# A change to a kernel

A Trainium2 kernel in Tile. Each change is traced through the code before it is run; then its result is given, and at the end why.

## The inputs

From the reference program:

~~~python
D_MODEL = 1024
BATCH = 1
SEQ = 1024
DEPTH = 1
DEC_BATCH = 1
DEC_SEQ = 32
PAST_LEN = 512
CHUNK = 64
HEAD_DIM = 64
ATT_WIDTH = D_MODEL // 2
N_HEADS = ATT_WIDTH // HEAD_DIM
N_KV_HEADS = N_HEADS // 2
GQA_GROUP = N_HEADS // N_KV_HEADS
ROT_DIM = HEAD_DIM // 4
ROPE_THETA = 500000.0
IDX_HEADS = 8
IDX_DIM = 64
TOPK_MAX = 256
RWKV_WIDTH = D_MODEL - ATT_WIDTH
RWKV_HEADS = RWKV_WIDTH // HEAD_DIM
W_LORA = 32
A_LORA = 32
G_LORA = 96
SHIFT_WIDTH = 3 * RWKV_WIDTH + W_LORA + A_LORA + G_LORA
PROJ_WIDTH = N_HEADS * HEAD_DIM + 2 * N_KV_HEADS * HEAD_DIM + IDX_HEADS * IDX_DIM + IDX_DIM + IDX_HEADS + SHIFT_WIDTH
D_FF = 4 * D_MODEL
NORM_EPS = 1e-6
GN_EPS = 64e-5
L2_EPS = 1e-12
kernel_name = 'hybrid_dsa_rwkv7_stream_step'
_drawn_inputs = setup_inputs
def setup_inputs(seed: int = 0) -> dict:
    key = jax.random.key(seed)
    ks = iter(jax.random.split(key, 40))
    def nrm(shape, scale):
        return jax.random.normal(next(ks), shape, jnp.float32) * scale
    L = DEPTH
    return {
        'x_prompt': nrm((BATCH, SEQ, D_MODEL), 1.0),
        'x_sample': nrm((DEC_BATCH, DEC_SEQ, D_MODEL), 1.0),
        'cache_k': nrm((L, DEC_BATCH, PAST_LEN, N_KV_HEADS, HEAD_DIM), 1.0),
        'cache_v': nrm((L, DEC_BATCH, PAST_LEN, N_KV_HEADS, HEAD_DIM), 1.0),
        'cache_kidx': nrm((L, DEC_BATCH, PAST_LEN, IDX_DIM), 1.0),
        'state_wkv': nrm((L, DEC_BATCH, RWKV_HEADS, HEAD_DIM, HEAD_DIM), 0.3),
        'state_shift': nrm((L, DEC_BATCH, 1, SHIFT_WIDTH), 1.0),
        'norm_mix': 1.0 + nrm((L, D_MODEL), 0.02),
        'w_in': nrm((L, D_MODEL, PROJ_WIDTH), D_MODEL ** -0.5),
        'q_gain': 1.0 + nrm((L, HEAD_DIM), 0.02),
        'k_gain': 1.0 + nrm((L, HEAD_DIM), 0.02),
        'kidx_ln_g': 1.0 + nrm((L, IDX_DIM), 0.02),
        'kidx_ln_b': nrm((L, IDX_DIM), 0.02),
        'mu_shift': jax.random.uniform(next(ks), (L, SHIFT_WIDTH), jnp.float32),
        'w0': nrm((L, RWKV_WIDTH), 0.5),
        'w2': nrm((L, W_LORA, RWKV_WIDTH), 0.5 * W_LORA ** -0.5),
        'a0': nrm((L, RWKV_WIDTH), 0.1),
        'a2': nrm((L, A_LORA, RWKV_WIDTH), 0.5 * A_LORA ** -0.5),
        'g2': nrm((L, G_LORA, RWKV_WIDTH), G_LORA ** -0.5),
        'k_k': 0.85 + nrm((L, RWKV_WIDTH), 0.05),
        'k_a': 1.0 + nrm((L, RWKV_WIDTH), 0.05),
        'r_k': nrm((L, RWKV_HEADS, HEAD_DIM), 0.1),
        'ln_x_g': 1.0 + nrm((L, RWKV_WIDTH), 0.02),
        'ln_x_b': nrm((L, RWKV_WIDTH), 0.02),
        'w_out': nrm((L, D_MODEL, D_MODEL), D_MODEL ** -0.5),
        'norm_ffn': 1.0 + nrm((L, D_MODEL), 0.02),
        'w_ff1': nrm((L, D_MODEL, D_FF), D_MODEL ** -0.5),
        'w_ff2': nrm((L, D_FF, D_MODEL), D_FF ** -0.5),
    }
def setup_inputs(seed=0):
    import zlib
    import numpy as np
    out = dict(_drawn_inputs(seed))
    spreads = {}
    factors = {'q_gain': 33.895,
     'kidx_ln_g': 2.737,
     'kidx_ln_b': 3.117,
     'k_k': 25.26,
     'ln_x_g': 7.378,
     'ln_x_b': 7.515,
     'norm_ffn': 3.21}
    for name, (base, spread) in spreads.items():
        noise = np.random.default_rng([zlib.crc32(name.encode()), seed]).standard_normal(out[name].shape)
        drawn = base * np.exp(spread * noise) if base else spread * noise
        out[name] = jnp.asarray(drawn.astype(out[name].dtype))
    for name, factor in factors.items():
        out[name] = (out[name] * factor).astype(out[name].dtype)
    return out
~~~

## The kernel

This version passes the check below. Parts that the changes do not touch are left out, as marked.

~~~python
import numpy as np
T=1056
OUTSHAPES={'y_prompt':(1024,1024),'y_sample':(32,1024),'k_prompt':(1024,256),'v_prompt':(1024,256),'kidx_prompt':(1024,64),
 'wkv_prompt':(8,64,64),'shift_prompt':(1696,),'k_sample':(32,256),'v_sample':(32,256),'kidx_sample':(32,64),'wkv_sample':(8,64,64),'shift_sample':(1696,)}
RAW=['w0','a0','x_prompt','x_sample','cache_k','cache_v','cache_kidx','state_wkv','w_in','w2','a2','g2','w_out','w_ff1','w_ff2']
def rope():
    inv=np.float32(500000.0)**(-np.arange(0,16,2,dtype=np.float32)/np.float32(16))
    pos=np.concatenate([np.arange(1024),512+np.arange(32),np.zeros(96)]).astype(np.float32)
    ang=(pos[:,None]*inv[None,:]).astype(np.float32)
    c=np.cos(ang.astype(np.float64)).astype(np.float32); s=np.sin(ang.astype(np.float64)).astype(np.float32)
    r=np.stack([np.concatenate([c,c],1),np.concatenate([-s,s],1)])
    return np.ascontiguousarray(r.reshape(2,9,128,16).transpose(0,2,1,3))
def gmask():
    s=np.arange(64)
    m=np.zeros((128,128),np.float32)
    m[:64,:64]=s[:,None]<s[None]; m[64:,:64]=m[:64,:64]
    m[:64,64:]=s[:,None]<=s[None]; m[64:,64:]=m[:64,64:]
    return m
def col(v,n=128):
    return np.ascontiguousarray(np.asarray(v).reshape(-1,128).T)
def padc(v):
    o=np.zeros((128,1),np.float32); o[:len(v),0]=v; return o
def shiftcols(v):
    return np.concatenate([padc(v[1536:1600]),padc(v[1600:1696])]+[padc(v[g*512+hp*128:g*512+hp*128+128]) for hp in range(4) for g in range(3)],1)
def pvec(I):
    f=lambda n:I[n][0]
    cols=[col(f('norm_mix')),col(f('norm_ffn')),
          shiftcols(f('mu_shift')),shiftcols(I['state_shift'][0,0,0]),
          col(f('w0')),col(f('a0')),col(f('k_k')),col(f('k_a')),col(f('r_k').reshape(-1)),col(f('ln_x_g')),col(f('ln_x_b'))]
    return np.ascontiguousarray(np.concatenate(cols,1).astype(np.float32))
def pack(I):
    A={n:np.ascontiguousarray(I[n]) for n in RAW}
# ... lines 33 to 39 left out
    A['eye16']=np.tile(np.eye(16,dtype=np.float32).reshape(1,256),(128,1))
# ... lines 41 to 52 left out
AF = mybir.ActivationFunctionType
ALU = mybir.AluOpType
AX = mybir.AxisListType
PSUM = bass.MemoryType.PSUM
DRAM = bass.MemoryType.DRAM
FMAX = 3.4028234663852886e38
BIG = 3.0e38
T = 1056
NT = 9
D = 1024
DEC = -0.5 * float(np.exp(-0.5))
TB = [(0, 352), (352, 352), (704, 352)]
ZB = [(1536, 64), (1600, 96)] + [(g * 512 + hp * 128, 128) for hp in range(4) for g in range(3)]
def rows_of(t):
    return 128 if t < 8 else 32
def keys_of(t):
    return 128 * (t + 1) if t < 8 else 544
class K:
    pass
def runs(o):
    r = []
    for a, n in o:
        if r and r[-1][0] + r[-1][1] == a:
            r[-1] = (r[-1][0], r[-1][1] + n)
        else:
            r.append((a, n))
    return r
def flat(a):
    return a.rearrange("p a b -> p (a b)")
def load_consts(S):
    nc, cp, I = S.nc, S.cp, S.I
    S.ident = cp.tile([128, 128], F32, name="ident")
    S.pv = cp.tile([128, I["pvec"].shape[1]], F32, name="pv")
    S.mhalf = cp.tile([128, 32], F32, name="mhalf")
    nc.gpsimd.memset(S.mhalf, -0.5)
    S.shl = cp.tile([128, 2, 14], F32, name="shl")
def shift_rows(S, rp, ps):
    nc, O = S.nc, S.O
    p = ps.tile([128, 512], F32, name="pr", bufs=PRB)
    nc.tensor.transpose(p[:28, :128], S.shl.rearrange("p a b -> p (a b)"), S.ident)
    so = S.rs.tile([28, 128], F32, name="tmp", bufs=2)
    nc.scalar.copy(so, p[:28, :128])
    for s, o in enumerate((O["shift_prompt"], O["shift_sample"])):
        nc.sync.dma_start(o[0:1536].rearrange("(a b) -> a b", a=12), so[s * 14:s * 14 + 12])
        nc.sync.dma_start(o[1536:1600].rearrange("(a b) -> a b", a=1), so[s * 14 + 12:s * 14 + 13, 0:64])
        nc.sync.dma_start(o[1600:1696].rearrange("(a b) -> a b", a=1), so[s * 14 + 13:s * 14 + 14, 0:96])
def rsqrt_small(S, out, in_, n):
    S.nc.gpsimd.tensor_tensor(out, in_, S.mhalf[:in_.shape[0], :n], op=ALU.pow)
def rms_rows(S, pool, x, xj, gbc, out, r):
    nc = S.nc
    ss = pool.tile([128, 3], F32, name="ss", bufs=2)[:r]
    nc.scalar.activation(xj, x, AF.Square, accum_out=ss[:, 0:1])
    nc.vector.tensor_scalar(ss[:, 1:2], ss[:, 0:1], 1.0 / D, 1e-6, op0=ALU.mult, op1=ALU.add)
    rsqrt_small(S, ss[:, 2:3], ss[:, 1:2], 1)
    nc.vector.scalar_tensor_tensor(out, x, ss[:, 2:3], gbc[:r], op0=ALU.mult, op1=ALU.mult)
def transpose_split(S, ps, tag, xs, hi, lo, t, r):
    nc = S.nc
    for q in range(2):
        pt = ps.tile([128, 4, 128], F32, name=tag, bufs=2)
        for b in range(4):
            f = (q * 4 + b) * 128
            nc.tensor.transpose(pt[:, b, :r], xs[:, f:f + 128], S.ident[:r, :r])
        dst = (slice(None), slice(q * 4, q * 4 + 4), slice(t * 128, t * 128 + r))
        nc.scalar.copy(hi[dst], pt[:, :, :r])
        nc.vector.tensor_tensor(lo[dst], pt[:, :, :r], hi[dst].bitcast(F32), op=ALU.subtract)
def phase_a(S, pwx, pwy, pa, pi, px, xp, ps, late):
    nc, I, O = S.nc, S.I, S.O
    w_in = I["w_in"][0]
    xh = xp.tile([128, 8, T], F32R, name="xh")
    xl = xp.tile([128, 8, T], F32R, name="xl")
    cs = pa.tile([128, NT, 16], F32, name="cs")
    sn = pa.tile([128, NT, 16], F32, name="sn")
    gains = pa.tile([128, 4, 64], F32, name="gains")
    def wprep(tag, o, n, dve=True):
        W = []
        pool, size = {"x": (pwx, 328), "y": (pwy, 512), "z": (late.get("pz"), 128)}[tag]
        for k in range(8):
            raw = pwx.tile([128, 512], F32, name="wraw", bufs=3)
            c = 0
            for a, m in runs(o if isinstance(o, list) else [(o, n)]):
                nc.sync.dma_start(raw[:, c:c + m], w_in[k * 128:(k + 1) * 128, a:a + m])
                c += m
            hi = pool.tile([128, size], F32R, name="wh" + tag, bufs=8)
            lo = pool.tile([128, size], F32R, name="wl" + tag, bufs=8)
            (nc.vector.tensor_copy if dve and k % HIM < HID else nc.scalar.copy)(hi[:, :n], raw[:, :n])
            nc.gpsimd.tensor_tensor(lo[:, :n], raw[:, :n], hi[:, :n].bitcast(F32), op=ALU.subtract)
            W.append((hi, lo))
        return W
    gbc = px.tile([128, D], F32, name="gbc")
    def x_load(t):
        r = rows_of(t)
        x = px.tile([128, D], F32, name="x", bufs=3)[:r]
        nc.sync.dma_start(x, I["x_prompt"][0][t * 128:t * 128 + r] if t < 8 else I["x_sample"][0])
        return x
    def x_tile(t, x):
        r = rows_of(t)
        rms_rows(S, px, x, junk2[:r], gbc, x, r)
        transpose_split(S, ps, "pt", x, xh, xl, t, r)
        if t == 8:
            for i, y in enumerate((xh, xl)):
                nc.gpsimd.tensor_copy(S.xs[:, :, 32 * i:32 * i + 32], y[:, :, 1024:T])
    def proj_tok(z, t, W, n):
        r = rows_of(t)
        acc = ps.tile([128, 512], F32, name="acc", bufs=ACB)
# ... lines 157 to 172 left out
    def rope(z, t, H):
        r = z.shape[0]
        t1 = pa.tile([128, 12, 16], F32, name="rt1", bufs=2)[:r, :H]
        t2 = pa.tile([128, 12, 16], F32, name="rt2", bufs=2)[:r, :H]
        c = cs[:r, t][:, None, :].to_broadcast([r, H, 16])
        s0 = sn[:r, t, 0:8][:, None, :].to_broadcast([r, H, 8])
        s1 = sn[:r, t, 8:16][:, None, :].to_broadcast([r, H, 8])
        nc.gpsimd.tensor_tensor(t1, z[:, :, 0:16], c, op=ALU.mult)
        nc.gpsimd.tensor_tensor(t2[:, :, 0:8], z[:, :, 8:16], s0, op=ALU.mult)
        nc.gpsimd.tensor_tensor(t2[:, :, 8:16], z[:, :, 0:8], s1, op=ALU.mult)
        nc.gpsimd.tensor_tensor(z[:, :, 0:16], t1, t2, op=ALU.add)
    iw = pa.tile([128, NT, 8], F32, name="iw")
    G = S.tk.tile([128, 4096], F32, name="G")
    S.sc, c = {4: G[:, 0:640], 8: G[:, 640:1304]}, 0
    for t in SLS[1]:
        n = 128 * (t + 1)
        S.sc[t] = S.late[:, c:c + n]
        c += n
    for t in (2, 3):
        S.sc[t] = S.tk.tile([128, 128 * (t + 1)], F32, name="AR", bufs=4)
    TK = []
    for SL in SLS:
        X = K()
        TK.append(X)
        X.SL, X.exact = SL, SL is SLS[0]
        for a, d in (("cnt", F32), ("nac", I32), ("cnd", I32), ("cns", F32), ("need", F32)):
            setattr(X, a, S.tk.tile([128, len(SL)], d, name=a + str(len(SL))))
        X.off = S.tk.tile([128, 2, len(SL)], F32, name="off" + str(len(SL)))
    ones = S.tk.tile([128, 1], F32, name="ones")
    nc.gpsimd.memset(ones, 1.0)
    junk, junk2 = [S.tk.tile([128, 1024], BF16, name="AR", bufs=4) for _ in range(2)]
    kiA = pi.tile([128, 1024], F32R, name="kiA")
    kiB = pi.tile([128, 1024], F32R, name="kiB")
    ksA = pi.tile([128, 544], F32R, name="ksA")
    ksB = pi.tile([128, 544], F32R, name="ksB")
    KN = {}
    def key_T(A, B, col, src, r):
        pt = ps.tile([128, 512], F32, name="pt", bufs=2)
        nc.tensor.transpose(pt[:, :r], flat(src), S.ident[:r, :r])
        nc.scalar.copy(A[:, col:col + r], pt[:, :r])
        nc.vector.tensor_tensor(B[:, col:col + r], pt[:, :r], A[:, col:col + r].bitcast(F32), op=ALU.subtract)
    def key_tile(t, W):
        r = rows_of(t)
        z = pa.tile([128, 328], F32, name="za", bufs=2)[:r]
# ... lines 217 to 219 left out
        st = pa.tile([128, 8], F32, name="st", bufs=2)[:r]
        nc.vector.tensor_reduce(st[:, 0:1], ik, AX.X, ALU.add)
        nc.vector.tensor_scalar(st[:, 1:2], st[:, 0:1], 1.0 / 64, None, op0=ALU.mult)
        xc = pa.tile([128, 64], F32, name="xc", bufs=2)[:r]
        nc.vector.tensor_scalar(xc, ik, st[:, 1:2], None, op0=ALU.subtract)
        jk = pa.tile([128, 64], F32, name="jk", bufs=2)[:r]
# ... lines 226 to 228 left out
        kn = pa.tile([128, 64], F32, name="kn", bufs=KNB)[:r]
# ... lines 230 to 235 left out
    def key_turn(t):
        r = rows_of(t)
        k2 = pa.tile([128, 2, 64], F32, name="ck", bufs=2)[:r]
        nc.gpsimd.tensor_copy(k2, KN.pop(t)[:, None, :].to_broadcast([r, 2, 64]))
        if t < 8:
            key_T(kiA, kiB, t * 128, k2, r)
        else:
            key_T(ksA, ksB, 512, k2, r)
    def cache_keys():
        for c in range(4):
            ck = pa.tile([128, 2, 64], F32, name="ck", bufs=2)
            for i in range(2):
                nc.sync.dma_start(ck[:, i], I["cache_kidx"][0, 0, c * 128:(c + 1) * 128])
            key_T(ksA, ksB, c * 128, ck, 128)
    def idx_tile(t, W):
        r = rows_of(t)
        z = pa.tile([128, 512], F32, name="zq", bufs=ZQB)[:r]
        proj_tok(z, t, W, 512)
        rope(z.rearrange("p (h d) -> p h d", h=8), t, 8)
        pt = ps.tile([128, 4, 128], F32, name="pt", bufs=2)
        for b in range(4):
            nc.tensor.transpose(pt[:, b, :r], z[:, b * 128:(b + 1) * 128], S.ident[:r, :r])
        qs = late["pj"].tile([128, 4, 2, 128], F32R, name="qs", bufs=2)
# ... lines 259 to 263 left out
        sc = S.sc[t]
        n = keys_of(t)
        A, B = (ksA, ksB) if t == 8 else (kiA, kiB)
        for h in range(8):
            w = iw[:r, t, h:h + 1]
            rl = late["pj"].tile([128, 1024], F32, name="rl", bufs=2)
            for c0 in range(0, n, 512):
                c1 = min(n, c0 + 512)
                pd = ps.tile([128, 512], F32, name="pd", bufs=6 - ACB)
# ... lines 273 to 280 left out
        if t < 8:
            nc.vector.memset(sc[0:64, n - 64:n], -1e38)
    def count(X, op, get, sc):
        for j, t in enumerate(X.SL):
            r = rows_of(t)
            n = S.sc[t].shape[1]
            jk = junk if X.exact or not hasattr(S, "at") else S.at.tile([128, 1024], BF16, name="junk", bufs=1)
            nc.vector.tensor_scalar(jk[:r, :n], sc[t][:r, :n], get(j, r), None, op0=op, op1=ALU.add,
                                    accum_out=X.cnt[:r, j:j + 1])
    def topk(X):
        cnt, nac, cnd, need, cns = X.cnt, X.nac, X.cnd, X.need, X.cns
        cf = cnd.bitcast(F32)
        def c_of(j, r):
            return cf[:r, j:j + 1]
        count(X, ALU.is_ge, lambda j, r: 0.0, S.sc)
        nc.vector.tensor_scalar(nac, cnt, 256.0, -1.0, op0=ALU.is_lt, op1=ALU.mult)
        nc.vector.tensor_scalar(cnd, nac, 1 << 30, None, op0=ALU.bitwise_xor)
        yield
        for i in range(30, -1, -1):
            if X.exact:
                count(X, ALU.is_lt, c_of, S.sc)
            else:
                for j, t in enumerate(X.SL):
                    r = rows_of(t)
                    n = S.sc[t].shape[1]
                    j2 = junk2 if i > LATE else S.at.tile([128, 1024], BF16, name="junk", bufs=1)
                    nc.scalar.activation(j2[:r, :n], S.sc[t][:r, :n], AF.Sign, bias=c_of(j, r), scale=-1.0,
                                         accum_out=cnt[:r, j:j + 1])
            nc.vector.tensor_tensor(nac, cnt, X.off[:, 0] if X.exact else X.off[:, 1], op=ALU.is_gt)
            nc.vector.scalar_tensor_tensor(cnd, nac, i, cnd, op0=ALU.logical_shift_left, op1=ALU.bitwise_xor)
            if i:
                nc.vector.tensor_scalar(cnd, cnd, 1 << (i - 1), None, op0=ALU.bitwise_xor)
            yield
        nc.vector.tensor_scalar(need, cf, 1.17549435e-38, None, op0=ALU.is_ge)
        nc.vector.scalar_tensor_tensor(need, cf, -1.17549435e-38, need, op0=ALU.is_le, op1=ALU.add)
        nc.vector.tensor_tensor(cf, cf, need, op=ALU.mult)
        if not X.exact:
            count(X, ALU.is_gt, c_of, S.sc)
            for j, t in enumerate(X.SL):
                r = rows_of(t)
                n = S.sc[t].shape[1]
                s = S.sc[t][:r, :n]
                e = S.at.tile([128, 1024], F32, name="s", bufs=XPB)[:r, :n]
                nc.vector.tensor_scalar(e, s, c_of(j, r), BIG, op0=ALU.is_le, op1=ALU.mult)
                nc.vector.tensor_tensor_reduce(out=e, in0=e, in1=s, op0=ALU.add, op1=ALU.min, scale=1.0, scalar=FMAX,
                                               accum_out=cns[:r, j:j + 1])
                yield
            nc.vector.tensor_scalar(need, cnt, 256.0, None, op0=ALU.is_ge)
            nc.vector.tensor_tensor(cns, cns, cf, op=ALU.subtract)
            nc.vector.tensor_tensor(cns, cns, need, op=ALU.mult)
            nc.vector.tensor_tensor(cf, cns, cf, op=ALU.add)
        nc.vector.tensor_scalar(cns, cf, -1.0, None, op0=ALU.mult)
        for j, t in enumerate(X.SL):
# ... lines 334 to 336 left out
            cum = (S.eq[j % 2] if X.exact else S.at.tile([128, 1024], F32, name="s", bufs=XPB))[:r, :g.shape[1]]
# ... lines 338 to 347 left out
    def norm_tile(t, W, H, gain, dst):
        r = rows_of(t)
        n = H * 64
        z = pa.tile([128, 512], F32, name="zq", bufs=ZQB)[:r, :n]
        proj_tok(z, t, W, n)
        qk = z.rearrange("p (h d) -> p h d", h=H)
        sq = pa.tile([128, 8, 64], F32, name="sq", bufs=1)[:r, :H]
        nc.scalar.square(sq, qk)
        st = pa.tile([128, 2, 8], F32, name="stq", bufs=2)[:r, :, :H]
# ... lines 357 to 363 left out
    def zs_block(i, W, o_, pool, mu1):
        zc, m = ZB[i]
        zm = pool.tile([128, T], F32, name="zm", bufs=ZMB)[:m]
        tm = pool.tile([128, T], F32, name="tm", bufs=ZMB)[:m]
        mu = S.pv[:m, 16 + i:17 + i]
        nc.gpsimd.memset(tm[:, 0:1], 0.0)
        for b, (o, n) in enumerate(TB):
            acc = ps.tile([128, 512], F32, name="acc", bufs=ACB)
# ... lines 372 to 380 left out
            with S.tc.high_priority(EVP) if i in EVI else nullcontext():
                if b == 2:
                    nc.scalar.copy(S.shl[:m, :, zc // 128 + (zc == 1600)], acc[:m, 319:352:32])
                if b in ZMD:
                    nc.vector.tensor_scalar(zm[:, o:o + n], acc[:m, :n], mu1[:m, i:i + 1], None, op0=ALU.mult)
# ... lines 386 to 390 left out
        nc.sync.dma_start(S.zsd[zc:zc + m], zm)
    tk = [topk(X) for X in TK]
    def main():
        pend = [x_load(0)]
        nc.sync.dma_start(gbc, I["norms"][0:1].partition_broadcast(128))
        nc.sync.dma_start(S.ident, I["ident"])
        pend.append(x_load(1))
        nc.vector.memset(S.sc[8][:, 544:664], FMAX)
        for X in TK:
            nc.gpsimd.memset(X.cnt, 0.0)
            nc.gpsimd.memset(X.cns, 0.0)
            for j, t in enumerate(X.SL):
                n = S.sc[t].shape[1]
                for i in range(2):
                    nc.gpsimd.memset(X.off[:, i, j:j + 1], float(n - 256 - 256 * i))
# ... lines 406 to 435 left out
    def step(n):
        calls[0] += 1
        for i, g in enumerate(tk):
            m = min(n if i == 0 else calls[0] % 2, left[i])
            left[i] -= m
            for _ in range(m):
                next(g)
    mu1 = pwx.tile([128, 14], F32, name="mu1")
    def main2():
        nc.gpsimd.memset(S.shl, 0.0)
        nc.gpsimd.tensor_scalar(mu1, S.pv[:, 16:30], -1.0, 1.0, op0=ALU.mult, op1=ALU.add)
        W = late["W"]
# ... lines 448 to 452 left out
        for t in range(NT):
            norm_tile(t, Wn, 8, 0, S.qd[t * 128:t * 128 + rows_of(t)])
            if t == 8:
                S.mb[7] = S.mp.tile([128, 1024], BF16, name="mb7")
            step(STEP)
    gs = [("x", [0]), ("y", [2, 5, 8, 11]), ("x", [3, 6]), ("y", [9, 12]), ("x", [4, 7]), ("z", [10]), ("x", [13, 1])]
    def cols(j):
        o = [(1608 + ZB[i][0], ZB[i][1]) for i in gs[j][1]]
        return o, sum(n for _, n in o)
    def main3(pool, j0, j1):
        for j in range(j0, j1):
            W = late["W"]
# ... lines 465 to 479 left out
    def masks():
        for _ in tk[0]:
            pass
        return tk[1]
    return main, main2, main3, masks
PAR = (slice(0, 64), slice(64, 128))
def rwkv_setup(S):
    nc, I = S.nc, S.I
    S.gm = S.rs.tile([128, 128], F32, name="gm")
    nc.sync.dma_start(S.gm, I["gmask"])
    S.bones = S.rs.tile([128, 2], F32, name="bones")
    nc.sync.dma_start(S.bones, I["bones"])
    bone2 = S.rs.tile([128, 128], F32, name="tmp", bufs=2)
    nc.sync.dma_start(bone2, I["bone2"])
    S.cen = S.rs.tile([128, 128], F32, name="cen")
    nc.vector.scalar_tensor_tensor(S.cen, bone2, -1.0 / 64, S.ident, op0=ALU.mult, op1=ALU.add)
    S.lm = S.rs.tile([128, 34], F32, name="lm")
    nc.sync.dma_start(S.lm, I["lanes"])
    S.ones = S.rs.tile([128, 64], F32, name="ones")
    nc.gpsimd.memset(S.ones, 1.0)
    S.hv = S.rs.tile([128, 4, 4], F32, name="hv")
# ... lines 501 to 503 left out
    S.g2 = S.rs.tile([96, 512], F32, name="g2")
    nc.sync.dma_start(S.g2, I["g2"][0])
    w = S.rs.tile([32, 2, 512], F32, name="tmp", bufs=2)
    nc.sync.dma_start(w[:, 0], I["w2"][0])
    nc.sync.dma_start(w[:, 1], I["a2"][0])
    S.w3 = S.rs.tile([96, 2, 512], F32R, name="w3")
# ... lines 510 to 512 left out
def eng(S, name, u):
    return S.nc.gpsimd if name in (POOLU0 if u == 0 else POOLU) else S.nc.vector
def rwkv_front(S, u, U, B):
# ... lines 516 to 518 left out
    U.n, U.NC, U.w, U.t0, U.u = n, NC, w, t0, u
    U.done = U.tokens = 0
    wr = S.rs.tile([32, 2, 256], F32, name="tmp", bufs=2)[:, :, :n]
    nc.sync.dma_start(wr[:, 0], S.zsd[1536:1568, t0:t0 + n])
    nc.sync.dma_start(wr[:, 1], S.zsd[1568:1600, t0:t0 + n])
    k_ = S.rs.tile([128, 4, 256], F32, name="k", bufs=1)
    def load(g, z):
        nc.sync.dma_start(z[:, :, :n], S.zsd[g * 512:g * 512 + 512, t0:t0 + n].rearrange("(h p) t -> p h t", p=128))
    load(1, k_)
    nc.scalar.activation(wr[:, 0], wr[:, 0], AF.Tanh)
    wa = S.rs.tile([96, 2, 256], F32R, name="wa", bufs=1)[:, :, :n]
# ... lines 530 to 533 left out
    def tmp():
        return S.rs.tile([128, 4, 256], F32, name="tmp", bufs=2)[:, :, :n]
    def lora(i, out):
        for g in range(2):
            p = S.ps.tile([128, 2, 256], F32, name=S.pr[0], bufs=S.pr[1])
            for h in range(2):
                hp = 2 * g + h
                nc.tensor.matmul(p[:, h, :n], S.w3[:, i, hp * 128:hp * 128 + 128], wa[:, i], start=True, stop=True)
            for h in range(2):
                hp = 2 * g + h
                nc.scalar.activation(out[:, hp], p[:, h, :n], AF.Tanh, scale=0.5, bias=S.hv[:, 2 + i, hp:hp + 1])
    sq = tmp()
    for hp in range(4):
# ... lines 547 to 552 left out
    tha = S.rf.tile([128, 4, 256], F32, name="tha", bufs=1)[:, :, :n]
    lora(1, tha)
    yield
    D1 = S.rf.tile([128, 4, 4, 65], F32, name="D1", bufs=1)[:, :, :NC, :w + 1]
    nc.gpsimd.memset(D1[:, :, :, 0], 0.0)
    for hp in range(4):
# ... lines 559 to 562 left out
    U.stage = 1
    r_ = S.rs.tile([128, 4, 256], F32, name="r", bufs=1)
    load(0, r_)
    r = r_[:, :, :n]
    kk = S.rf.tile([128, 4, 256], F32, name="kk", bufs=1)[:, :, :n]
# ... lines 568 to 571 left out
    Ep = S.rf.tile([128, 4, 4, 65], F32, name="Ep", bufs=1)[:, :, :NC, :w + 1]
# ... lines 573 to 575 left out
    U.PC = S.rs.tile([128, 4, 4], F32, name="PC", bufs=3)
    nc.gpsimd.tensor_copy(U.PC[:, :NC].rearrange("p c h -> p h c"), Ep[:, :, :, w])
    f = tmp()
    for hp in range(4):
# ... lines 580 to 586 left out
    KB = S.P[U.i % 2].tile([128, 4, 4, 2, 64], F32, name="KB", bufs=1)
    U.KB = KB
    if w < 64:
        nc.gpsimd.memset(KB[:, 0, :, :, w:64], 0.0)
    def chunked(dst, a, E, e):
        e.tensor_tensor(dst, a, E, op=ALU.mult)
    def by_chunk(a):
        return a.rearrange("p h (c t) -> p h c t", t=w)
    for par in range(2):
# ... lines 596 to 599 left out
    for hp in range(4):
        nc.vector.scalar_tensor_tensor(rk[:, hp], r[:, hp], S.pv[:, 60 + hp:61 + hp], k[:, hp], op0=ALU.mult, op1=ALU.mult)
    U.bst = head_stat(S, S.ps, rk, n, "bst")
    U.stage = 2
    yield
    U.AR = []
    U.G = S.G[U.i % 2]
    for c in range(NC):
        while B and B.done <= c:
            yield
        AR = S.P[U.i % 2].tile([128, 4, 2, 64], F32, name="AR", bufs=4)
# ... lines 611 to 615 left out
        p = [S.ps.tile([128, 4, 128], F32, name=S.pr[0], bufs=S.pr[1]) for _ in range(2)]
        for hp in range(4):
            for par in range(2):
                nc.tensor.matmul(p[par][:, hp], KB[PAR[par], c, hp].rearrange("p a b -> p (a b)"),
                                 AR[PAR[par], hp].rearrange("p a b -> p (a b)"), start=True, stop=True)
        for par in range(2):
            nc.vector.tensor_tensor(U.G[:, par, c], p[par], S.gm[:, None, :].to_broadcast([128, 4, 128]), op=ALU.mult)
# ... lines 623 to 625 left out
    U.finish = lane_inverse(S, U, nc.vector if u in DINV else nc.gpsimd)
    S.fronts += 1
    yield
def rwkv_prelude(S, rp, U):
    nc = S.nc
    n, t0 = U.n, U.t0
    U.v = v = rp.tile([128, 4, 256], F32, name="v", bufs=2)[:, :, :n]
    nc.sync.dma_start(v, S.zsd[1024:1536, t0:t0 + n].rearrange("(h p) t -> p h t", p=128))
    U.zg = zg = rp.tile([96, 256], F32, name="zg", bufs=2)
    nc.sync.dma_start(zg[:, :n], S.zsd[1600:1696, t0:t0 + n])
    nc.scalar.activation(zg[:, :n], zg[:, :n], AF.Tanh, scale=0.5)
    nc.vector.tensor_scalar(zg[:, :n], zg[:, :n], 0.5, 0.5, op0=ALU.mult, op1=ALU.add)
def rwkv_tokens(S, rp, ps, U, c):
    nc, w = S.nc, U.w
    KBs = rp.tile([128, 2, 4, 64], F32, name="KBs", bufs=TOKB)
    VU = rp.tile([128, 2, 4, 64], F32, name="VU", bufs=TOKB)
    if w < 64:
        nc.gpsimd.memset(VU, 0.0)
    for par in range(2):
        p = ps.tile([128, 4, 64], F32, name=TOKP[0], bufs=TOKP[1])
        for hp in range(4):
            nc.tensor.transpose(p[:, hp], U.KB[PAR[par], c, hp].rearrange("p a b -> p (a b)"), S.ident[PAR[par], PAR[par]])
        nc.scalar.copy(KBs[:, par], p)
    p = ps.tile([64, 4, 2, 64], F32, name=TOKP[0], bufs=TOKP[1])
    for hp in range(4):
        nc.tensor.transpose(p[:w, hp].rearrange("p a b -> p (a b)"), U.v[:, hp, c * w:c * w + w], S.ident)
    for par in range(2):
        nc.scalar.copy(VU[par * 64:par * 64 + w, par], p[:w, :, par])
    U.tokens = c + 1
    return KBs, VU
def rwkv_join(S, ps, U):
    nc = S.nc
    X1 = U.X1.rearrange("p (c h) t -> p c h t", c=4)
    def pc():
        return ps.tile([128, 512], F32, name="pr", bufs=PRB).rearrange("p (a b c) -> p a b c", a=4, b=4)
    p = pc()
    for cc in range(4):
        for hp in range(4):
            for par, b in ((0, 64), (1, 0)):
                nc.tensor.matmul(p[b + 32:b + 64, cc, hp], U.G[b:b + 32, par, cc, hp, 32:64], X1[b:b + 32, cc, hp],
                                 start=True, stop=True)
    for par, b in ((0, 64), (1, 0)):
        nc.scalar.copy(X1[b + 32:b + 64], p[b + 32:b + 64])
    p = pc()
    for cc in range(4):
        for hp in range(4):
# ... lines 672 to 674 left out
    for par, b in ((0, 64), (1, 0)):
        nc.scalar.copy(U.G[b:b + 32, par, :, :, 32:64], p[b:b + 32])
def head_stat(S, ps, sq, n, name="rn"):
    nc = S.nc
    nt = (n + 127) // 128
    r = min(n, 128)
    p = ps.tile([128, 2, 4, 2], F32, name=S.pr[0], bufs=S.pr[1])
    for t in range(nt):
        for hp in range(4):
            nc.tensor.matmul(p[:r, t, hp], sq[:, hp, t * 128:t * 128 + r], S.bones, start=True, stop=True)
    rn = S.rs.tile([128, 16], F32, name=name, bufs=3)[:r, :nt * 8]
    nc.vector.tensor_copy(rn, p[:r, :nt].rearrange("p a b c -> p (a b c)"))
    return rn
def head_bcast(S, ps, rn, n):
    nc = S.nc
    r, nt = rn.shape[0], rn.shape[1] // 8
    x = S.rs.tile([128, 2, 4, 128], F32, name="tmp", bufs=2)[:r, :nt]
    nc.scalar.copy(x.rearrange("p a b (c d) -> p (a b c) d", c=2), rn[:, :, None].to_broadcast([r, nt * 8, 64]))
    for g in range(2):
        p = ps.tile([128, 2, 256], F32, name=S.pr[0], bufs=S.pr[1])
        for h in range(2):
            for t in range(nt):
                nc.tensor.transpose(p[:, h, t * 128:t * 128 + r], x[:, t, 2 * g + h], S.ident[:r, :r])
        yield g, p[:, :, :n]
def lane_inverse(S, U, eng):
    nc = S.nc
    t0 = S.rf2.tile([128, 1024], F32, name="L", bufs=1)
    t1 = S.rf2.tile([128, 1024], F32, name="Yl", bufs=1)
    tm = S.rf2.tile([128, 64], F32, name="tl", bufs=1)
    G = U.G
    def v(t, o, m, w):
        return t[:, o:o + m * w].rearrange("p (a b) -> p a b", a=m)
# ... lines 707 to 710 left out
    def part(par, p, b):
        return G[p:p + 32, par, :, :, 32 * b:32 * b + 32].rearrange("p c h t -> p (c h) t")
# ... lines 713 to 727 left out
    def finish():
        def pj():
            return S.ps.tile([128, 16, 32], F32, name=S.pr[0], bufs=S.pr[1])
# ... lines 731 to 745 left out
        if U.w == 64:
            U.X1 = S.P[0].tile([128, 16, 32], F32, name="X1", bufs=1)
# ... lines 748 to 751 left out
def rwkv_back(S, rp, ps, U, state):
    nc, I, O = S.nc, S.I, S.O
    n, NC, w, u = U.n, U.NC, U.w, U.u
    G, AR = U.G, U.AR
    y = rp.tile([128, 4, 4, 64], F32, name="y", bufs=YB)
    def pc():
        return ps.tile([128, 512], F32, name="pc", bufs=1)
    def quarter(p):
        return p[:, 0:256].rearrange("p (a b) -> p a b", a=4)
# ... lines 761 to 765 left out
    if u == 4:
        st = rp.tile([128, 4, 64], F32, name="st", bufs=3)
        si = S.rs.tile([64, 8, 64], F32, name="tmp", bufs=2)
        nc.sync.dma_start(si, I["state_wkv"][0, 0].rearrange("h v k -> v h k"))
        p = quarter(pc())
        for hp in range(4):
            nc.tensor.transpose(p[:, hp], si[:, 2 * hp:2 * hp + 2].rearrange("p a b -> p (a b)"), S.ident[0:64, 0:64])
        nc.scalar.copy(st, p)
    for c in range(NC):
        KBs, VU = tok[c]
# ... lines 776 to 778 left out
        for hp, par in pairs:
            a, b = PAR[par], PAR[1 - par]
            nc.tensor.matmul(pR[b, hp], G[a, par, c, hp, 0:64], VU[a, par, hp], start=(hp == 0), stop=(first and hp == 3))
        if not first:
            for hp, par in pairs:
                a, b = PAR[par], PAR[1 - par]
                nc.tensor.matmul(pR[b, hp], AR[c][a, hp, 0], st[a, hp], start=False, stop=(hp == 3))
        rh = rp.tile([128, 4, 64], F32, name="rh", bufs=2)
# ... lines 787 to 789 left out
        for hp in range(4):
            for par in range(2):
                b = PAR[1 - par]
                nc.tensor.matmul(pU[b, hp], G[b, par, c, hp, 0:64], rh[b, hp], start=True, stop=True)
        nc.vector.tensor_copy(VU[64:128, 0], pU[64:128])
        nc.scalar.copy(VU[0:64, 1], pU[0:64])
        yield
        pS = quarter(pc())
        for hp in range(4):
            for par in range(2):
                nc.tensor.matmul(pS[PAR[par], hp], KBs[:, par, hp], VU[:, par, hp], start=True, stop=True)
        sn = rp.tile([128, 4, 64], F32, name="st", bufs=3)
        pcb = U.PC[:, c][:, :, None].to_broadcast([128, 4, 64])
        if first:
            nc.vector.tensor_tensor(sn, pS, pcb, op=ALU.mult)
        else:
            nc.vector.tensor_tensor(sn, pS, st, op=ALU.add)
            nc.vector.tensor_tensor(sn, sn, pcb, op=ALU.mult)
        yield
        pY = quarter(ps.tile([128, 512], F32, name="pr", bufs=PRB))
        for hp, par in pairs:
            nc.tensor.matmul(pY[PAR[par], hp], VU[:, par, hp], G[:, par, c, hp, 64:128], start=(hp == 0), stop=(first and hp == 3))
        if not first:
            for hp, par in pairs:
                a = PAR[par]
                nc.tensor.matmul(pY[a, hp], st[a, hp], AR[c][a, hp, 1], start=False, stop=(hp == 3))
        nc.scalar.copy(y[:, :, c], pY)
        st = sn
        U.done = c + 1
# ... lines 819 to 827 left out
    U.done = 4
    state["st"] = st
    if u >= 3:
        p = pc()[0:64].rearrange("p (a b c) -> p a b c", a=2, b=4)
        p2 = ps.tile([128, 512], F32, name="pr", bufs=PRB)[0:64].rearrange("p (a b c) -> p a b c", a=2, b=4)
        for hp in range(4):
            nc.tensor.transpose(p[:, 0, hp], st[0:64, hp], S.ident[0:64, 0:64])
        for hp in range(4):
            nc.tensor.transpose(p2[:, 1, hp], st[64:128, hp], S.ident[64:128, 64:128])
        so = S.rs.tile([64, 4, 2, 64], F32, name="tmp", bufs=2)
# ... lines 838 to 843 left out
    U.y = y
    yield
def rwkv_norm(S, rp, ps, U):
# ... lines 847 to 851 left out
    sq = S.rs.tile([128, 4, 256], F32, name="tmp", bufs=2)[:, :, :n]
    for g in range(2):
        p = ps.tile([128, 2, 256], F32, name="pr", bufs=PRB)[:, :, :n]
# ... lines 855 to 869 left out
    for g in range(2):
        p = ps.tile([128, 2, 256], F32, name="pr", bufs=PRB)[:, :, :n]
# ... lines 872 to 877 left out
YB = 2
JOFF = 1000
def rwkv_all(S, order):
    state = {"st": None}
    S.units = units = [K() for _ in order]
    fronts = []
    for i, U in enumerate(units):
        U.i, U.stage, U.tok = i, 0, []
        U.next = units[i + 1] if i + 1 < len(units) else None
        fronts.append(rwkv_front(S, order[i], U, units[i - 2] if i > 1 else None))
    def ahead(i):
        for _ in fronts[i]:
            if units[i].stage == 2 and i + 1 < len(order) and PRE and i >= PREI:
                break
            yield
        else:
            return
        yield
        for _ in range(PRE):
            next(fronts[i + 1])
            yield
        yield from fronts[i]
    def norm(i):
        if i >= 0:
            yield from rwkv_norm(S, S.P[0], S.ps, units[i])
        if 0 <= i + 2 < len(order):
            rwkv_prelude(S, S.P[0], units[i + 2])
    def first():
        U = units[0]
# ... lines 907 to 913 left out
        U.begun = True
# ... lines 915 to 918 left out
    for i in range(-2, len(order) + 1):
        gens = []
        B = front = None
        if i > 0:
            back = rwkv_back(S, S.P[0], S.ps, units[i], state) if i < len(order) else None
        if i >= -1:
            gens.append(norm(i - 1))
            if back:
                B = units[max(i, 0)]
# ... lines 928 to 938 left out
def attn_load(S, j, samp):
# ... lines 940 to 942 left out
    for which in "kv":
        if samp:
            x = S.at.tile([128, 5, 64], F32, name=which + "s", bufs=1)
            nc.sync.dma_start(x[:, 0:4], I["cache_" + which][0, 0, :, j].rearrange("(t p) d -> p t d", p=128))
            nc.sync.dma_start(x[0:32, 4], O[which + "_sample"][:, cs])
        else:
            x = S.rs.tile([128, 8, 64], F32, name=which + "p", bufs=1)
# ... lines 950 to 952 left out
def attn_all(S, ap, ps):
# ... lines 954 to 956 left out
    J, W = {}, {}
    def prep(j, samp):
        nt, n, sx = (5, 544, "s") if samp else (8, 1024, "p")
        kt, vt = S.kv.pop((j, samp), None) or attn_load(S, j, samp)
        A, B = [ap.tile([128, 1024], F32R, name=x, bufs=1)[:, :n] for x in ("K", "Kl")]
        for t0 in range(0, nt, 4):
            t1 = min(nt, t0 + 4)
            p = ps.tile([128, 512], F32, name="ptr", bufs=PTB)
            r = 32 if t0 == 4 and samp else 128
            k2 = ap.tile([128, 4, 2, 64], F32, name="k2", bufs=1)
# ... lines 967 to 974 left out
    def query(k):
# ... lines 976 to 981 left out
        w.m = ap.tile([128, 8], F32, name="m", bufs=3)[:r]
        q = ap.tile([128, 128], F32, name="q", bufs=2)[:r]
        nc.sync.dma_start(q, S.qd[t * 128:t * 128 + r, j * 128:j * 128 + 128])
        p = ps.tile([128, 512], F32, name="ptr", bufs=PTB)[0:64, 0:256]
        for h in range(2):
            nc.tensor.transpose(p[:, h * 128:h * 128 + r], q[:, h * 64:h * 64 + 64], S.ident[:r, :r])
        w.Q = X = ap.tile([128, 2, 128], F32R, name="Q", bufs=2)
# ... lines 989 to 991 left out
    def scores(k, h):
        j, t = items[k]
        w = W[k]
        r, n, X = w.r, w.n, w.Q
        A, _, B = J[j, t == 8]
        w.s[h] = s = ap.tile([128, 1024], F32, name="s", bufs=XPB)[:r, :n]
        m = w.m[:, h * 3:h * 3 + 2]
        for i, c0 in enumerate(range(0, n, 512)):
            c1 = min(n, c0 + 512)
            pd = ps.tile([128, 512], F32, name="pd", bufs=PDB)[:r, :c1 - c0]
# ... lines 1002 to 1007 left out
        S.pace = v.ins, a.ins
    def inverse_sums(k):
        w = W[k]
        nc.vector.reciprocal(w.m[:, 6:8], w.m[:, 6:8])
        w.x = ap.tile([128, 2, 64], F32, name="x", bufs=2)[:w.r]
        nc.gpsimd.tensor_copy(w.x, w.m[:, 6:8][:, :, None].to_broadcast([w.r, 2, 64]))
    def turn(k, g):
# ... lines 1015 to 1017 left out
        p = ps.tile([128, 2, 2, 128], F32, name="ptr", bufs=PTB)
        hi = ap.tile([128, 2, 2, 128], F32, name="ph", bufs=PH)
# ... lines 1020 to 1026 left out
    def product(k, g, nk, x, hi):
# ... lines 1028 to 1030 left out
        if g == 0:
            w.pb = ps.tile([128, 512], F32, name="po", bufs=1)
            w.po = w.pb[:, 0:r]
        po = w.po
        V = J[j, t == 8][1]
# ... lines 1036 to 1043 left out
        t1 = ap.tile([128, 128], F32, name="t1", bufs=2)[:, :r]
# ... lines 1045 to 1048 left out
    def begin(k):
        j, t = items[k]
        if t == 8 or (j, t) in turned:
            prep(j, t == 8)
        query(k)
        yield
        for h in range(2):
            scores(k, h)
            yield
        inverse_sums(k)
        yield
    N = len(items)
# ... lines 1061 to 1078 left out
def split_w(S, raw, hi, lo, i):
    nc = S.nc
    nc.scalar.copy(hi, raw)
    (nc.vector if i % 2 else nc.gpsimd).tensor_tensor(lo, raw, hi.bitcast(F32), op=ALU.subtract)
WORD = (6, 7, 0, 1, 2, 3, 4, 5)
SLOT = ("k", "r", "w3", "tha", "kk", "L", "Yl", "D1", "Ep")
def slot(S, i, dt):
    return (S.rs if i < 3 else S.rf2 if SLOT[i] in ("L", "Yl") else S.rf).tile([128, D], dt, name=SLOT[i], bufs=1)
def load_w_out(S):
    S.wraw = {}
    for i, k in enumerate(WORD):
        S.wraw[k] = raw = slot(S, i, F32)
        S.nc.sync.dma_start(raw, S.I["w_out"][0, k * 128:k * 128 + 128])
def split_w_out(S):
    S.wout = {}
    g = S.P[1].tile([128, 4, D], F32R, name="G")
    b = S.P[1].tile([128, 2, D], F32R, name="KB")
    for i, k in enumerate(WORD):
# ... lines 1097 to 1099 left out
        else:
            hi = [S.P[1].tile([128, 512], F32R, name="AR", bufs=4) for _ in range(2)]
# ... lines 1102 to 1107 left out
        S.wout[k] = hi, lo
def project(S, t, x, o, of, tag):
    nc, I, ps = S.nc, S.I, S.ps
# ... lines 1111 to 1124 left out
    for g in range(2):
        acc = ps.tile([128, 512], F32, name=tag, bufs=2)
# ... lines 1127 to 1143 left out
def project_early(S, rp, tiles):
    o2 = rp.tile([128, 2, 2, 8, 128], F32R, name="G")
    x2 = rp.tile([128, 2, D], F32, name="KB", bufs=1)
    for i, t in enumerate(tiles):
        project(S, t, x2[:, i % 2], o2[:, i % 2], lambda: rp.tile([128, 4, 128], F32, name="AR", bufs=4), "pr")
        yield
def phase_c(S, pools, ps):
    nc, tc, I, O = S.nc, S.tc, S.I, S.O
    with tc.tile_pool(name="hn", bufs=1) as hp_, tc.tile_pool(name="w1", bufs=1) as w1p:
        def load_w1(p, n, f, i):
            raw = p.tile([128, 8, 128], F32, name="w1r", bufs=n)
            nc.sync.dma_start(raw, I["w_ff1"][0, :, f:f + 128].rearrange("(k p) f -> p k f", p=128))
            hi = p.tile([128, 8, 128], F32R, name="w1h", bufs=n)
            lo = p.tile([128, 8, 128], F32R, name="w1l", bufs=n)
            split_w(S, raw, hi, lo, i)
            return hi, lo
        hh = hp_.tile([128, 8, T], F32R, name="hh")
        hl = hp_.tile([128, 8, T], F32R, name="hl")
        with tc.tile_pool(name="wg", bufs=1) as wg, tc.tile_pool(name="wp", bufs=1) as wp:
            gbc = wg.tile([128, D], F32, name="gbc")
            of = lambda: wp.tile([128, 4, 128], F32, name="of", bufs=2)
            for t in CORD:
                r = rows_of(t)
                o = None if t in EARLYT else wp.tile([128, 2, 8, 128], F32R, name="o2", bufs=2)
                x = wp.tile([128, D], F32, name="xr", bufs=2)[:r]
# ... lines 1169 to 1174 left out
                xj = S.rs.tile([128, D], F32, name="tmp", bufs=2)[:r]
# ... lines 1176 to 1180 left out
        with tc.tile_pool(name="ff", bufs=1) as fp:
            ya = fp.tile([128, 8, T], F32, name="ya")
            NE = 8
            for e in range(NE):
                H2 = []
                for b in range(4):
                    f0 = (e * 4 + b) * 128
                    w1h, w1l = W1.pop() if W1 else load_w1(fp, 2, f0, b)
                    h2h = fp.tile([128, T], F32R, name="h2h", bufs=5)
                    h2l = fp.tile([128, T], F32R, name="h2l", bufs=5)
                    H2.append((h2h, h2l))
                    for o, n in TB:
                        acc = ps.tile([128, 512], F32, name="pd", bufs=PDB)[:, :n]
# ... lines 1194 to 1198 left out
                        rl = fp.tile([128, 352], F32, name="rl", bufs=3)[:, :n]
# ... lines 1200 to 1203 left out
                for m_ in range(8):
                    c = slice(m_ * 128, m_ * 128 + 128)
                    raw = fp.tile([128, 4, 128], F32, name="w2r", bufs=2)
                    nc.sync.dma_start(raw, I["w_ff2"][0, e * 512:e * 512 + 512, c].rearrange("(k p) f -> p k f", p=128))
                    w2h = fp.tile([128, 4, 128], F32R, name="w2h", bufs=3)
                    w2l = fp.tile([128, 4, 128], F32R, name="w2l", bufs=3)
                    split_w(S, raw, w2h, w2l, m_)
                    for o, n in TB:
                        acc = ps.tile([128, 512], F32, name=("pr", "po", "pr", "pc")[o // 352 + m_ & 3], bufs=2 if o // 352 + m_ & 1 == 0 else 1)[:, :n]
# ... lines 1213 to 1223 left out
                    if e == NE - 1:
                        for t0, nt in ((0, 4), (4, 4), (8, 1)):
                            r = rows_of(t0)
                            h = fp.tile([r, nt, 128], F32, name="hres%d" % r, bufs=HRB)
                            nc.scalar.dma_start(h, S.hd[t0 * 128:t0 * 128 + nt * r, c].rearrange("(t p) f -> p t f", p=r))
                            pt = ps.tile([128, 4, 128], F32, name="ptr", bufs=PTB)[:r, :nt]
# ... lines 1230 to 1234 left out
STEP = 1
PREI = 0
F0 = 200
F1 = 0
HRB = 4
EVP = 300
EVI = (13, 1)
PRP = 0
EARLYT = (0, 1, 2)
CORD = (3, 0, 4, 1, 5, 2, 8, 7, 6)
TOKP = ("pr", 2)
TOKN = 1
PRB = 2
PDB = 2
PTB = 2
PRE = 2
EARLYF = 3
MA = 8
ATT0 = 0
BOFF = 300
TOKB = 3
FOFF = 0
EARLY = 0
POOLU0 = ('k','tha','KB0')
POOLU = ('tha',)
RORD = (0, 1, 2, 3, 4)
RAT = 1
XPB = 3
DINV = ()
EARLIER, LATER = (8, 0, 1, 2, 3, 4), (5, 7, 6)
PASSES = ((0, EARLIER), (1, EARLIER), (2, EARLIER + LATER), (3, EARLIER + LATER), (0, LATER), (1, LATER))
LATE = 15
PACE = 5
ZQB = 3
ACB = 2
HIM = 2
HID = 0
ZMD = ()
PHM = 2
PHD = (1,)
ZMB = 2
EI = 5
SLS = ((2,3,4,8),(5,6,7))
IDXO = (2,3,4,5,8,6,7)
PH = 4
AHEAD = 6
LAG = 3
WBT = 3
CKT = 6
LAGT = 3
KNB = 5
OFF = 0
def body(tc, I, O, dbg=None):
    nc = tc.nc
    S = K()
    S.nc, S.tc, S.I, S.O, S.dbg = nc, tc, I, O, dbg or {}
    pool = lambda **kw: tc.tile_pool(bufs=1, **kw)
    with pool(name="const") as cp, pool(name="dram", space=DRAM) as dp:
        S.cp, S.dp = cp, dp
        load_consts(S)
        S.qd = dp.tile([T, 512], F32, name="qd")
        S.zsd = dp.tile([1696, T], F32, name="zsd")
        S.od = dp.tile([1024, T], F32, name="od")
        S.hd = dp.tile([T, 1024], F32, name="hd")
        def opened(name, side="left"):
            p = pool(name=name, side=side)
            return p, p.__enter__()
        def close(*ps):
            for p in ps:
                p.__exit__(None, None, None)
        mask, S.mp = opened("mask")
        mp = S.mp
        S.mb = {t: mp.tile([rows_of(t), keys_of(t)], BF16, name=f"mb{t}") for t in range(NT) if t != 7}
        S.xs = mp.tile([128, 8, 64], F32R, name="mb7")
        S.late = mp.tile([128, sum(128 * (t + 1) for t in SLS[1])], F32, name="late")
        p1a, S.tk = opened("p1a", "right")
        with pool(name="xnt") as xp, pool(name="psA", space=PSUM) as ps:
# ... lines 1312 to 1325 left out
            eq = te.tile([128, 2, 1024], F32, name="KB")
# ... lines 1327 to 1349 left out
        rb, rp = opened("rb")
        at, S.at = opened("at")
        rf2, S.rf2 = opened("rf2", "right")
        psb = pool(name="psB", space=PSUM)
        S.ps = ps = psb.__enter__()
        S.pr = ("pr", PRB)
        class P1:
            def tile(self, shape, dt, name, bufs=1):
                return (te if name == "KB" else S.tk).tile(shape, dt, name=name, bufs=bufs)
        S.P = [rp, P1()]
        S.G = [rp.tile([128, 2, 4, 4, 128], F32, name="G")]
# ... lines 1361 to 1366 left out
        S.G.append(S.tk.tile([128, 2, 4, 4, 128], F32, name="G"))
# ... lines 1368 to 1393 left out
SHAPES = [(1, 1024, 1024), (1, 32, 1024), (1, 1, 1024, 4, 64), (1, 1, 1024, 4, 64), (1, 1, 1024, 64),
          (1, 1, 8, 64, 64), (1, 1, 1, 1696), (1, 1, 32, 4, 64), (1, 1, 32, 4, 64), (1, 1, 32, 64),
          (1, 1, 8, 64, 64), (1, 1, 1, 1696)]
def kernel(**inputs):
# ... lines 1398 to 1402 left out
    for n, a in ins.items():
        arrays[f"in_{n}_dram"] = a
        I[n] = nc.dram_tensor(f"in_{n}_dram", a.shape, mybir.dt.from_np(a.dtype), kind="ExternalInput").ap()
    for i, (n, s) in enumerate(OUTSHAPES.items()):
        O[n] = nc.dram_tensor(f"out_{i}_dram", s, F32, kind="ExternalOutput").ap()
# ... lines 1408 to 1412 left out
~~~

## The check

Each version is built for the chip and then run in the instruction-level simulator with its race detector on. The run must end, and the outputs must be finite and agree with the reference within bounds. A version can fail by a data race, a semaphore race, a deadlock, NaN or inf, wrong values, a read of memory that it has not written, or a refusal by the build. The simulator fills memory that was never written with NaN and refuses most reads of bytes that still belong to an earlier tile. Tile gives a tile its slot at its first write; tiles of one tag take their slots in the order in which the code first writes them, while other ready work may be reordered; a deadlock over slots is found when the kernel is built.

## Change 1, to the kernel above

~~~diff
--- before.py
+++ after.py
@@ -197,7 +197,7 @@
         X.SL, X.exact = SL, SL is SLS[0]
         for a, d in (("cnt", F32), ("nac", I32), ("cnd", I32), ("cns", F32), ("need", F32)):
             setattr(X, a, S.tk.tile([128, len(SL)], d, name=a + str(len(SL))))
-        X.off = S.tk.tile([128, 2, len(SL)], F32, name="off" + str(len(SL)))
+        X.off = S.tk.tile([128, len(SL)], F32, name="off" + str(len(SL)))
     ones = S.tk.tile([128, 1], F32, name="ones")
     nc.gpsimd.memset(ones, 1.0)
     junk, junk2 = [S.tk.tile([128, 1024], BF16, name="AR", bufs=4) for _ in range(2)]
@@ -298,7 +298,11 @@
         yield
         for i in range(30, -1, -1):
             if X.exact:
-                count(X, ALU.is_lt, c_of, S.sc)
+                count(X, ALU.is_ge, c_of, S.sc)
+                nc.vector.tensor_scalar(nac, cnt, 256.0, float(1 << i), op0=ALU.is_lt, op1=ALU.mult)
+                nc.vector.scalar_tensor_tensor(cnd, nac, (1 << i) >> 1, cnd, op0=ALU.bitwise_xor, op1=ALU.bitwise_xor)
+                yield
+                continue
             else:
                 for j, t in enumerate(X.SL):
                     r = rows_of(t)
@@ -306,7 +310,7 @@
                     j2 = junk2 if i > LATE else S.at.tile([128, 1024], BF16, name="junk", bufs=1)
                     nc.scalar.activation(j2[:r, :n], S.sc[t][:r, :n], AF.Sign, bias=c_of(j, r), scale=-1.0,
                                          accum_out=cnt[:r, j:j + 1])
-            nc.vector.tensor_tensor(nac, cnt, X.off[:, 0] if X.exact else X.off[:, 1], op=ALU.is_gt)
+            nc.vector.tensor_tensor(nac, cnt, X.off, op=ALU.is_gt)
             nc.vector.scalar_tensor_tensor(cnd, nac, i, cnd, op0=ALU.logical_shift_left, op1=ALU.bitwise_xor)
             if i:
                 nc.vector.tensor_scalar(cnd, cnd, 1 << (i - 1), None, op0=ALU.bitwise_xor)
@@ -401,8 +405,7 @@
             nc.gpsimd.memset(X.cns, 0.0)
             for j, t in enumerate(X.SL):
                 n = S.sc[t].shape[1]
-                for i in range(2):
-                    nc.gpsimd.memset(X.off[:, i, j:j + 1], float(n - 256 - 256 * i))
+                nc.gpsimd.memset(X.off[:, j:j + 1], float(n - 512))
         Wa = wprep("x", [(1536, 72), (768, 256)], 328, False)
         nc.sync.dma_start(cs, I["rope"][0])
         nc.sync.dma_start(sn, I["rope"][1])
@@ -637,15 +640,14 @@
     nc.vector.tensor_scalar(zg[:, :n], zg[:, :n], 0.5, 0.5, op0=ALU.mult, op1=ALU.add)
 def rwkv_tokens(S, rp, ps, U, c):
     nc, w = S.nc, U.w
-    KBs = rp.tile([128, 2, 4, 64], F32, name="KBs", bufs=TOKB)
+    KBs = rp.tile([128, 4, 2, 64], F32, name="KBs", bufs=TOKB)
     VU = rp.tile([128, 2, 4, 64], F32, name="VU", bufs=TOKB)
     if w < 64:
         nc.gpsimd.memset(VU, 0.0)
-    for par in range(2):
-        p = ps.tile([128, 4, 64], F32, name=TOKP[0], bufs=TOKP[1])
-        for hp in range(4):
-            nc.tensor.transpose(p[:, hp], U.KB[PAR[par], c, hp].rearrange("p a b -> p (a b)"), S.ident[PAR[par], PAR[par]])
-        nc.scalar.copy(KBs[:, par], p)
+    p = ps.tile([128, 4, 2, 64], F32, name=TOKP[0], bufs=TOKP[1])
+    for hp in range(4):
+        nc.tensor.transpose(p[:, hp].rearrange("p a b -> p (a b)"), U.KB[:, c, hp].rearrange("p a b -> p (a b)"), S.ident)
+    nc.scalar.copy(KBs, p)
     p = ps.tile([64, 4, 2, 64], F32, name=TOKP[0], bufs=TOKP[1])
     for hp in range(4):
         nc.tensor.transpose(p[:w, hp].rearrange("p a b -> p (a b)"), U.v[:, hp, c * w:c * w + w], S.ident)
@@ -797,7 +799,7 @@
         pS = quarter(pc())
         for hp in range(4):
             for par in range(2):
-                nc.tensor.matmul(pS[PAR[par], hp], KBs[:, par, hp], VU[:, par, hp], start=True, stop=True)
+                nc.tensor.matmul(pS[PAR[par], hp], KBs[:, hp, par], VU[:, par, hp], start=True, stop=True)
         sn = rp.tile([128, 4, 64], F32, name="st", bufs=3)
         pcb = U.PC[:, c][:, :, None].to_broadcast([128, 4, 64])
         if first:
~~~

### Trace

1. The hunks, in order.
 - `X.off` shrinks from `[128, 2, len(SL)]` to `[128, len(SL)]`.
 - `topk`: for `X.exact` the count becomes `is_ge`. `nac` becomes (cnt<256)·2^i and `cnd` takes both bit flips in one `scalar_tensor_tensor`, then `yield` and `continue`. Buffers: `cnt`, `nac`, `cnd` of SL (2,3,4,8).
 - The inexact compare reads `X.off` whole.
 - `main` writes only n-512 into `X.off`.
 - `rwkv_tokens`: `KBs` becomes `[128, 4, 2, 64]`. Eight half-height transposes and two copies become four full transposes and one copy, PSUM tag "pr" (`TOKP`).
 - `rwkv_back` reads `KBs[:, hp, par]`.

2. `X.off`. The memset loop writes columns 0 to len(SL)-1 on 128 partitions, so every byte read by `nac, cnt, X.off` is written. For t=5, n=768 the value is 256, which is what `float(n - 256 - 256 * i)` gave at i=1. The exact set writes it and never reads it. The value is right; closed.

3. Bit step on live rows. The start is `cnd = nac ^ 1<<30`, with nac 0 or -1, so cnd is 0x40000000 or 0xBFFFFFFF.
 - i=30, too few: nac=2^30, and (2^30 ^ 2^29) ^ cnd removes bit 30 and sets bit 29. Enough: nac=0, and only bit 29 is flipped.
 - i=15: 2^15 and 2^14 in the same way.
 - i=0: the scalar is 1>>1 = 0, so only bit 0 may flip.

 The old form did the same by a shift and a conditional second XOR. The test cnt_ge<256 equals cnt_lt>n-256 for finite scores. 2^30 is exact in fp32 and fits int32.

4. Are the operands legal? `nac` is int32 from an fp32 compare and multiply, as in the initial `op0=ALU.is_lt, op1=ALU.mult`. Both ops of the next instruction are bitwise on int32. The Trainium skill's page on DVE scalar operands and raw-bit mode says an immediate is then a raw 32-bit pattern, so 2^29 passes intact. Each `nac` is read by the next instruction on the same engine; that dependency goes through tile access history, which Tile tracks. No race follows.

5. Generator pacing: the exact path yields once per i, as before, so `step`'s accounting sees 1+31 turns. The `continue` skips only the shared tail, which the new two lines replace.

6. Rows that are not live. t=8 is column j=3 of the exact set and `rows_of(8)` is 32. `count` writes `X.cnt[:r, j:j + 1]`, so partitions 32 to 127 of column 3 keep `nc.gpsimd.memset(X.cnt, 0.0)`. The `nac` and `cnd` operations cover all 128 partitions. What does the search do there?
 - Initial: cnt=0<256, nac=-1, cnd=0xBFFFFFFF.
 - Old loop: 0 > 664-256=408 is false, so `nac` is 0 and only bits 29 to 0 flip. The magnitude shrinks, and after i=0 cnd is 0x80000000, which is -0.0. Finite.
 - New loop: 0<256 is true on each trip. i=30: 0xBFFFFFFF ^ 2^30 ^ 2^29 = 0xDFFFFFFF. i=29: 0xEFFFFFFF. i=23: cnd becomes ~(2^22) = 0xFFBFFFFF, whose exponent is all ones and mantissa nonzero: a NaN pattern. i=0: ~1 ^ 1 = 0xFFFFFFFF, a NaN.

7. Is that pattern ever read as float? Inside the loop, `c_of` takes `cf[:r, ...]`, 32 rows, and the XORs are int32. After the loop, `nc.vector.tensor_scalar(need, cf, 1.17549435e-38, None, op0=ALU.is_ge)` reads `cf` whole, 128 partitions and four columns. Both comparisons give 0 on NaN. Then `nc.vector.tensor_tensor(cf, cf, need, op=ALU.mult)` gives NaN·0 = NaN, written as fp32. The line `nc.vector.tensor_scalar(cns, cf, -1.0, ...)` writes NaN into `cns` too. These are 96 partitions of column 3, on every run and every schedule.

8. Does anything reset those rows? The printed lines that write `cnt` are the memset and the `:r` accumulators. Lines 406 to 435 of `main` are left out and not counted on. Does the NaN reach an output? The consuming loop at 334 to 336 is left out. The printed uses of thresholds slice `:r`, so the NaN probably stays in dead rows. The finding is therefore NaN on the way rather than in an output. The full-width `memset` of `cnt` kept this dead region finite in the old search.

9. Could live rows reach NaN candidates as well? For t=2 the smallest visible count is 320 with the rest at -1e38, so at least 256 finite keys pass well above -FMAX. For t=8 the FMAX padding is 120 columns, which cannot reach 256 alone. Live thresholds stay finite.

10. `rwkv_tokens`. `U.KB[:, c, hp]` is [128, 2, 64], flattened to 128×128; with the full `S.ident` the output partition is (a b) and the free index is the input partition, 64·par+k. That is `p[:, hp, par, k]`, the old `p[:, hp]` of each parity. `p` is 4·2·64·4 = 2048 bytes, one bank. The four transposes write disjoint columns and none accumulates. Both halves were read before, and `KB[:, 0, :, :, w:64]` is zeroed for w=32. Values match.

11. `KBs`. The size is unchanged at 2 KiB per partition, and one copy fills all of it. `KBs[:, hp, par]` is [128, 64] contiguous, the matching layout for `pS`. "pr" gets one tile fewer per call with two slots, allocated and copied out in order, so no new wait cycle arises. The left-out parts of `rwkv_back` might use `KBs`; this is not guessed at.

12. Weighing. The layout change and the live-row bit search come out right. The fault is certain on every schedule: at the end of the exact search `cf` holds NaN on partitions 32 to 127 of the t=8 column, and the float operations read and rewrite it. The remaining doubt is whether the check objects to NaN in rows that no output uses. The forecast is a failure by NaN on the way, met at the `need`/`cf` lines.

Verdict before the run: it produces NaN or inf (chance of passing: 30 in 100).

### Result

The version produced NaN or inf.

~~~text
NonfiniteError: cnd4_118 has 96 nan elements, 18.75%
~~~

## Trying a fix

Steps 6 and 7 found it: `cnd4` is the exact set's `cnd`, and its 96 NaNs, 18.75% of 128·4, are rows 32 to 127 of the t=8 column. Their stale zero `cnt` must read as enough keys once the negative start is set.

~~~diff
--- before.py
+++ after.py
@@ -296,4 +296,6 @@
         nc.vector.tensor_scalar(nac, cnt, 256.0, -1.0, op0=ALU.is_lt, op1=ALU.mult)
         nc.vector.tensor_scalar(cnd, nac, 1 << 30, None, op0=ALU.bitwise_xor)
+        if X.exact:
+            nc.vector.memset(cnt, 256.0)
         yield
         for i in range(30, -1, -1):
~~~

Dead rows still start at 0xBFFFFFFF, but now read 256 on every trip, so only bits 29 to 0 flip and they end at 0x80000000, the old -0.0. Live rows of `cnt` are overwritten by each count before use, and Tile orders the memset after the read into `nac`. No space is added. The remaining risk is a fault in the `KBs` layout, or in a left-out user of it, that the NaN stop hid. Chance of passing: 88 in 100.

The patched version passed the check.

The run confirms that the NaN is gone and that the kept search and `KBs` hunks pass with it; it was not run on a chip. The patch cures the fault for the check and gives up nothing but one more `memset`. "must read as enough keys" is too strong: updating `cnd` on live rows alone would also leave 0xBFFFFFFF, finite. The other set has 128 live rows per tile, so it needs no mending.

## Why change 1 failed

Rows that a count never writes still take part in a full-width bitwise search, so their fixed count must lead to a finite pattern before `need` and `cf` are computed as floats. That follows from the `:r` accumulator against the unsliced `nac`, `cnd` and `cf` lines. Before the change, `is_gt` against 664-256=408 was false for the stale zero, and the search ended at -0.0.

A chip is likely unharmed: printed per-tile threshold reads slice `:r`, `mb8` has 32 rows, and the Trainium skill's page on VectorE makes its lanes independent; lines 334 to 336 are left out.

On a chip. Only the checker objects to this; by the code and the pages no harm to the result on a chip follows (not run).

The trace in hindsight. Steps 6 and 7 decided it: the stale zeros, the walk to 0xFFFFFFFF, then the full-width float read and multiply. Recounted: 0xDFFFFFFF, 0xEFFFFFFF, 0xFFBFFFFF and 408 all hold. Step 3's "removes bit 30 and sets bit 29" fits only the start 0x40000000; from 0xBFFFFFFF the same XOR sets bit 30 and clears bit 29, as step 6 has it. The result settles step 12's doubt whether NaN in unused rows is refused. Step 8's view that the NaN stays in dead rows rested partly on left-out lines 334 to 336. No second fault showed; steps 2, 4, 5, 10 and 11, and the rest of step 3, fit the pass of the patched version, which keeps all those lines.

To carry over. When a bitwise threshold search gets a new compare, run it also with the initial count on partitions that the counting never writes, and check whether the final bit pattern is read full-width as a float.
